# A change to a kernel

A Trainium2 kernel in raw Bass. Each change is traced through the code before it is run; then its result is given, and at the end why.

## The inputs

From the reference program:

~~~python
D_MODEL = 1024
BATCH = 1
SEQ = 512
DEPTH = 1
DEC_BATCH = 8
DEC_SEQ = 8
PAST_LEN = 4096
PAGE_SIZE = 128
D_LRU = D_MODEL // 2
D_RET = D_MODEL - D_LRU
N_LRU_BLOCKS = 8
LRU_BLOCK = D_LRU // N_LRU_BLOCKS
CONV_W = 4
LRU_C = 8.0
N_RET_HEADS = 4
RET_DK = D_RET // N_RET_HEADS
RET_DV = D_RET // N_RET_HEADS
D_QK = N_RET_HEADS * RET_DK
RET_CHUNK = 128
ROPE_BASE = 10000.0
D_IN_PROJ = 2 * D_LRU + 2 * D_QK + 2 * D_RET
SPLITS = (D_LRU, 2 * D_LRU, 2 * D_LRU + D_QK, 2 * D_LRU + 2 * D_QK, 2 * D_LRU + 2 * D_QK + D_RET)
N_EXPERT_GROUPS = 4
EXPERTS_PER_GROUP = 4
N_EXPERTS = N_EXPERT_GROUPS * EXPERTS_PER_GROUP
TOP_K_IN_GROUP = 2
D_EXPERT = 256
NORM_EPS = 1e-6
GN_EPS = 1e-5
kernel_name = 'hymba_rglru_retention_hmoe_step'
F32 = jnp.float32
~~~

The reference program's inputs, by name, type and shape:

~~~text
x_prompt: float32 [1, 512, 1024]
x_sample: float32 [8, 8, 1024]
state_conv: float32 [1, 8, 3, 512]
state_lru: float32 [1, 8, 512]
state_ret: float32 [1, 8, 4, 128, 128]
c_prompt: float32 [1, 1024]
c_sample: float32 [8, 1024]
w_mod: float32 [1, 1024, 6144]
b_mod: float32 [1, 6144]
norm_pre_mix: float32 [1, 1024]
norm_post_mix: float32 [1, 1024]
norm_pre_ffn: float32 [1, 1024]
norm_post_ffn: float32 [1, 1024]
w_in: float32 [1, 1024, 3072]
conv_w: float32 [1, 4, 512]
conv_b: float32 [1, 512]
w_rgate: float32 [1, 8, 64, 64]
b_rgate: float32 [1, 8, 64]
w_igate: float32 [1, 8, 64, 64]
b_igate: float32 [1, 8, 64]
lru_lambda: float32 [1, 512]
ret_gn_w: float32 [1, 512]
w_out: float32 [1, 1024, 1024]
w_router_group: float32 [1, 1024, 4]
b_router_group: float32 [1, 4]
w_router_expert: float32 [1, 1024, 16]
b_router_expert: float32 [1, 16]
w_exp_gate: float32 [1, 16, 1024, 256]
w_exp_up: float32 [1, 16, 1024, 256]
w_exp_down: float32 [1, 16, 256, 1024]
~~~

## The kernel

This version passes the check below. Parts that the changes do not touch are left out, as marked.

~~~python
import math
from contextlib import ExitStack
import numpy as np
import concourse.bass as bass
from concourse import mybir
ALU = mybir.AluOpType
# ... lines 7 to 12 stand in the diff
DB, DT = 8, 8
NS = DB * DT
NTOK = SEQ + NS
KT = D // P
DL = 512
MT = DL // P
CONVW = 4
NH = 4
DK = 128
PAST = 4096
NE = 16
NG = 4
EPG = 4
FE = 256
FT = FE // P
NORM_EPS = 1e-6
GN_EPS = 1e-5
TILES = SEQ // P + 1
SROWS = NS
# ... lines 32 to 37 stand in the diff
GAMMA_STEP = [math.exp(DT * g) for g in LOG_G]
C_ID = 0
C_MP = C_ID + P
C_MS = C_MP + P
C_COS = C_MS + NS
C_SIN = C_COS + TILES * 64
C_DQ = C_SIN + TILES * 64
# ... lines 45 to 51 stand in the diff
    c[:, C_ID:C_ID + P] = np.eye(P)
    c[:, C_MP:C_MP + P] = i[:, None] <= i[None, :]
    s = np.arange(NS)
# ... lines 55 to 57 left out
    inv = np.float32(10000.0) ** (-np.arange(half, dtype=np.float32) / np.float32(half))
    for t in range(TILES):
        pos = (t * P + i if t < TILES - 1 else PAST + i % DT).astype(np.float32)
        ang = (pos[:, None] * inv[None, :].astype(np.float32)).astype(np.float32)
        c[:, C_COS + t * 64:C_COS + (t + 1) * 64] = np.cos(ang.astype(np.float64))
        c[:, C_SIN + t * 64:C_SIN + (t + 1) * 64] = np.sin(ang.astype(np.float64))
    for h in range(NH):
        c[:, C_DQ + h] = np.exp((i + 1) * LOG_G[h]) * DK ** -0.5
        c[:, C_DQ + NH + h] = np.exp((i % DT + 1) * LOG_G[h]) * DK ** -0.5
        c[:, C_DK + h] = np.exp(-(i + 1) * LOG_G[h])
        c[:, C_DK + NH + h] = np.exp(-(i % DT + 1) * LOG_G[h])
# ... lines 69 to 77 stand in the diff
    out += [("in", 1, 0), ("in", 1, 1)] + [("mod", 2, k) for k in range(KT)]
    out += [("in", c, h) for c in range(2, 6) for h in range(2)]
    out += [("out", n, h) for n in range(2) for h in range(2)]
    for e in range(NE):
        out += [("wg", e, 0), ("wu", e, 0), ("wd", e, 0)]
    return out
def used_up(piece):
    kind, a, b = piece
    if kind == "mod":
        return {0: 0, 1: 10, 2: 30}[a] + b
    if kind == "in":
# ... lines 89 to 95 stand in the diff
    slot, before, nth = {}, {}, {}
    for p in weight_pieces():
        s = min(range(SLOTS), key=lambda j: held[j][0])
        slot[p], before[p] = s, held[s][1]
        uses[s] += 1
        nth[p] = uses[s]
        held[s] = (used_up(p), p)
    return slot, before, nth
def build(nc, x_prompt, x_sample, state_conv, state_lru, state_ret, c_prompt, c_sample, w_mod, b_mod,
          norm_pre_mix, norm_post_mix, norm_pre_ffn, norm_post_ffn, w_in, conv_w, conv_b, w_rgate,
          b_rgate, w_igate, b_igate, lru_lambda, ret_gn_w, w_out, w_router_group, b_router_group,
          w_router_expert, b_router_expert, w_exp_gate, w_exp_up, w_exp_down, consts,
          y_prompt, y_sample, conv_prompt, lru_prompt, ret_prompt, conv_sample, lru_sample,
# ... lines 109 to 119 stand in the diff
        ring = sb("ring", [P, SLOTS, SLOT])
        hy = sb("hy", [P, MT, NTOK])
        outbT = sb("outbT", [P, NH, NTOK])
        rowsT = sb("rowsT", [P, 416])
        con = sb("con", [P, NCONST])
        modT = sb("modT", [P, 4, 4, 32])
        wgate = sb("wgate", [P, 2, MT, 64])
        gnw = sb("gnw", [P, DL])
        wrt = sb("wrt", [P, KT, NG + NE])
        brt = sb("brt", [P, NG + NE])
        ss = sb("ss", [P, 4, TILES, 2])
        softp = sb("softp", [P, 8, MT])
        gst = sb("gst", [P, NH, 6])
        gmv = sb("gmv", [P, NH, 2])
        grs = sb("grs", [P, NH])
# ... lines 135 to 140 stand in the diff
        arena = sb("arena", [P, 14336])
        def region(at, *dims):
            v = arena[:, at:at + int(np.prod(dims))]
            if len(dims) == 2:
                v = v.rearrange("p (a b) -> p a b", b=dims[1])
            return v
        xn = region(0, TILES, D)
        bm = region(5120, NMOD, 512)
        nm = region(6656, NMOD, 512)
        crow = hy[0:32, 0:2, :].rearrange("p a b -> p (a b)")[:, 0:D]
        par = hy[0:8, 2, 0:DL]
        srow = hy[0:32, 3, 0:DL]
        xr = [region(8192 + i * XRW, XRW) for i in range(2)]
        xc = [region(9408 + i * NTOK, NTOK) for i in range(2)]
        ge = [region(10560 + i * NTOK, NTOK) for i in range(2)]
        R, I, Q = (region(11712 + i * NTOK, NTOK) for i in range(3))
        A = region(13440, NTOK)
        Z = ge[1]
        qs, ks, tB, tS, kr1, vv1, gg1, kr0, vv0, gg0, qr, S, qT, kT, sm, ob = (
            region(i * 512, 512) for i in range(16))
        kr, vv, gg = [kr0, kr1], [vv0, vv1], [gg0, gg1]
        s0 = [region(0, DB, DK), region(1024, DB, DK)]
        vblk = region(2048, DB, DK)
        tab = {n: region(8192 + i * D, D)
               for i, n in enumerate(("g1p", "g1s", "a2p", "a2s", "s2p", "s2s"))}
        tab["g2p"], tab["g2s"] = tab["a2p"], tab["a2s"]
        t1 = region(3072, D)
        u2 = [region(4096, D), region(5120, D)]
        junk = region(6144, D)
        Y = region(0, TILES, D)
# ... lines 171 to 181 stand in the diff
        cT = rowsT[:, 0:256].rearrange("p (k r) -> p k r", r=32)
        parT = rowsT[:, 256:288].rearrange("p (m r) -> p m r", r=8)
# ... lines 184 to 192 left out
        landed = [sem(f"landed{i}") for i in range(SLOTS)]
# ... lines 194 to 248 left out
        s_x1 = sem("s_x1")
        s_xsq = sem("s_xsq")
        s_u2 = sem("s_u2")
        s_u2T = sem("s_u2T")
        s_u2Te = sem("s_u2Te")
        s_rtr = sem("s_rtr")
        s_lg = sem("s_lg")
# ... lines 256 to 261 stand in the diff
        s_hTp = sem("s_hTp")
        s_hTe = sem("s_hTe")
        s_dn = sem("s_dn")
        s_y = sem("s_y")
        s_fsq = sem("s_fsq")
        s_g2 = sem("s_g2")
        s_fin = sem("s_fin")
        s_store = sem("s_store")
# ... lines 270 to 275 stand in the diff
        s_dev = sem("s_dev")
        s_msum = sem("s_msum")
# ... lines 278 to 283 left out
        used = {}
        for p in weight_pieces():
            kind, a, b = p
            if kind == "mod":
                used[p] = (s_mod, KT * a + b + 1)
            elif kind == "in":
                used[p] = (s_xr, MT * (a + 1)) if a < 2 else (s_proj, 4 * (TILES - 1) + a - 1)
# ... lines 291 to 299 stand in the diff
        def spread(eng, parts, done):
            for name, k in parts:
                eng.dma_start(tab[name + "p"], mod_rows_dram[0:1, k * D:(k + 1) * D]
                              .to_broadcast([P, D])).then_inc(done, 16)
                for b in range(DB):
                    eng.dma_start(tab[name + "s"][b * DT:(b + 1) * DT, :],
# ... lines 306 to 314 stand in the diff
                dst = ring[:, slot[p], :]
                if kind == "mod":
                    src = w_mod[0, b * P:(b + 1) * P, a * 2048:(a + 1) * 2048]
                elif kind in ("in", "out"):
                    w = w_in if kind == "in" else w_out
                    src = w[0, b * 4 * P:(b + 1) * 4 * P, a * 512:(a + 1) * 512].rearrange(
                        "(k p) n -> p k n", p=P)
                    dst = dst.rearrange("p (k n) -> p k n", n=512)
                elif kind == "wd":
                    src = w_exp_down[0, a].rearrange("(k p) n -> p k n", p=P)
                    dst = dst.rearrange("p (k n) -> p k n", n=D)
                else:
                    w = w_exp_gate if kind == "wg" else w_exp_up
# ... lines 328 to 333 stand in the diff
            pool.memset(ss[:], 1.0).then_inc(s_zero, 1)
            pool.memset(eps[:, 0:1], NORM_EPS).then_inc(s_zero, 1)
# ... lines 336 to 354 left out
            for j in range(4):
                pool.dma_start(bm[32 * j:32 * j + 32, :, :],
                               b_mod.rearrange("a (g j n) -> a g j n", g=NMOD, j=4)[:, :, j, :]
                               .to_broadcast([32, NMOD, 512])).then_inc(s_bm, 16)
            for gq, j0, w in ((0, 2, norm_pre_mix), (1, 0, norm_post_mix), (2, 0, norm_pre_ffn),
                              (2, 2, norm_post_ffn)):
                for j in range(2):
                    q0 = 32 * (j0 + j)
                    pool.dma_start(nm[q0:q0 + 32, gq, :], w[0:1, j * 512:(j + 1) * 512]
                                   .to_broadcast([32, 512])).then_inc(s_bm, 16)
            for gi, w in enumerate((w_rgate, w_igate)):
                wv = w[0].rearrange("(m a) j k -> a j m k", a=2)
                for a in range(2):
                    pool.dma_start(wgate[64 * a:64 * a + 64, gi, :, :], wv[a]).then_inc(s_wg, 16)
            pool.dma_start(gnw[:], ret_gn_w.to_broadcast([P, DL])).then_inc(s_misc, 16)
# ... lines 370 to 373 left out
            pool.dma_start(brt[:, 0:NG], b_router_group.to_broadcast([P, NG])).then_inc(s_misc, 16)
            pool.dma_start(brt[:, NG:], b_router_expert.to_broadcast([P, NE])).then_inc(s_misc, 16)
# ... lines 376 to 395 left out
            for h in range(NH):
# ... lines 397 to 408 left out
                pool.tensor_tensor(
                    out=vblk[0:NS], in0=vv[0][0:NS, None, h * DK:(h + 1) * DK].to_broadcast([NS, DB, DK]),
                    in1=con[0:NS, C_BM:C_BM + DB].unsqueeze(2).to_broadcast([NS, DB, DK]),
# ... lines 412 to 416 left out
            pool.wait_ge(s_snew, 2 * NH)
            pool.dma_start(ret_sample[0, :, NH - 1].rearrange("b k e -> k b e"),
# ... lines 419 to 424 stand in the diff
        def _(pe):
            def mm(out, lhsT, rhs, first, last):
                return nc.tensor.matmul(out, lhsT, rhs, start=first, stop=last)
            def turn(out, src):
                return nc.tensor.transpose(out, src, ident[0:src.shape[0], 0:src.shape[0]])
# ... lines 430 to 432 left out
            for k in range(KT):
                turn(bank[0][:, 32 * k:32 * k + 32], crow[:, k * P:(k + 1) * P])
            for m in range(MT):
                turn(bank[0][:, 256 + 8 * m:264 + 8 * m], par[:, m * P:(m + 1) * P])
            for m in range(MT):
                last = turn(bank[0][:, 288 + 32 * m:320 + 32 * m], srow[:, m * P:(m + 1) * P])
# ... lines 439 to 614 left out
            for t in range(TILES + 1):
                steps = [lambda: turn_qk(t - 1), lambda: scores(t - 1), lambda: outputs(t - 1),
# ... lines 617 to 626 left out
            def out_proj(t):
# ... lines 628 to 631 left out
                if t >= 2:
                    pe.wait_ge(s_x1, t - 1)
                for c in range(2):
                    for k in range(KT):
                        w = weights(pe, ("out", c, k // 4)).rearrange("p (k n) -> p k n", n=512)
                        src = hy[:, k] if k < MT else outbT[:, k - MT]
# ... lines 638 to 640 left out
            def turn_u2(t):
                n = rows(t)
                pe.wait_ge(s_u2, t + 1)
                if t == 0:
                    pe.wait_ge(s_snew, 2 * NH)
                else:
                    pe.wait_ge(s_u2Te, 2 * t)
                for hf in range(2):
                    for k in range(4):
                        last = turn(bank[4 + hf][:, k * P:k * P + n],
                                    u2[t % 2][0:n, (4 * hf + k) * P:(4 * hf + k + 1) * P])
                    last.then_inc(s_u2T, 1)
                pe.wait_ge(s_u2Te, 2 * t + 2)
# ... lines 654 to 656 left out
                else:
                    pe.wait_ge(s_lg, t)
                for k in range(KT):
                    last = mm(bank[6][0:n, 0:NG + NE], uT[:, k, t * P:t * P + n], wrt[:, k, :],
                              k == 0, k == KT - 1)
                last.then_inc(s_rtr, 1)
            for t in range(TILES + 1):
                if t < TILES:
# ... lines 665 to 712 stand in the diff
                return nc.scalar.activation(out, src, func, **kw).then_inc(done, 1)
            act.dma_start(x[:, 0:TILES - 1, :], x_prompt[0].rearrange("(t p) d -> p t d", p=P))\
# ... lines 715 to 717 left out
            act.dma_start(con[:], consts).then_inc(s_con, 16)
            act.wait_ge(s_c, 32)
            f(crow, crow, ACT.Silu, s_silu)
            act.wait_ge(s_zero, 4)
            act.wait_ge(s_x, 32)
            for t in range(TILES):
                n = rows(t)
# ... lines 725 to 788 left out
            def take(t, c):
                n = rows(t)
                kind = NH * (t == TILES - 1)
                act.wait_ge(s_proj, 4 * t + c + 1)
                if c < 2:
                    dst, col = ((qs, C_DQ), (ks, C_DK))[c]
# ... lines 795 to 850 left out
            def square_x(t):
                n = rows(t)
                act.wait_ge(s_x1, t + 1)
                f(junk[0:n], x[0:n, t], ACT.Square, s_xsq, accum_out=ss[0:n, 2, t, 0:1])
                act.wait_ge(s_xsq, t + 1)
                f(ss[0:n, 2, t, 0:1], ss[0:n, 2, t, 0:1], ACT.Sqrt, s_x1rms, scale=1.0 / D,
                  bias=eps[0:n, 0:1])
            def take_u2T(t):
                n = rows(t)
                for hf in range(2):
                    act.wait_ge(s_u2T, 2 * t + hf + 1)
                    f(uT[:, 4 * hf:4 * hf + 4, t * P:t * P + n],
                      bank[4 + hf][:].rearrange("p (k i) -> p k i", i=P)[:, :, 0:n], ACT.Copy,
                      s_u2Te)
            for t in range(TILES + 1):
# ... lines 866 to 904 stand in the diff
            v = nc.vector
            count = [0]
            def link(ins):
                count[0] += 1
                ins.then_inc(s_vec, 1)
                dve.wait_ge(s_vec, count[0])
# ... lines 911 to 923 left out
            v.tensor_scalar(softp[:, 2], softp[:, 1], 1.0, None, ALU.add).then_inc(s_spin, 1)
# ... lines 925 to 936 left out
            def mod_rows(gq, b):
# ... lines 938 to 942 left out
                dve.wait_ge(s_mod, KT * (gq + 1))
# ... lines 944 to 950 left out
            for k in range(1, KT, 2):
                if k == 7:
                    dve.wait_ge(s_uTp, 8)
                v.tensor_scalar(uT[:, k, 0:SEQ], bank[k % 7 + 1][:],
                                modT[:, k % 4, 2 + k // 4, 0:1], modT[:, k % 4, k // 4, 0:1],
                                ALU.mult, ALU.add).then_inc(s_uTd, 1)
# ... lines 957 to 989 left out
            def rg_lru(m):
# ... lines 991 to 1007 left out
                v.tensor_tensor_scan(hy[:, m], A, I, 0.0, ALU.mult, ALU.add).then_inc(s_lru, 1)
# ... lines 1009 to 1031 left out
            def rotate(t, c):
                n = rows(t)
                src, dst = ((qs, qr), (ks, kr[t % 2]))[c]
# ... lines 1035 to 1053 left out
                v.tensor_tensor(out=halves(dst)[:, :, 1], in0=halves(dst)[:, :, 1],
                                in1=halves(tB)[:, :, 1], op=ALU.add).then_inc(s_rot, 1)
# ... lines 1056 to 1065 left out
            def advance(t):
                dve.wait_ge(s_kv, t + 1)
                dve.wait_ge(s_o, t + 1)
                if t == 0:
                    src = bank[5]
                else:
                    link(v.tensor_tensor(out=tS, in0=S, in1=bank[5][:], op=ALU.add))
                    src = tS
# ... lines 1074 to 1130 left out
            def after_mixer(t):
# ... lines 1132 to 1144 left out
                v.tensor_tensor(out=x[0:n, t], in0=x[0:n, t], in1=t1[0:n], op=ALU.add)\
                    .then_inc(s_x1, 1)
                dve.wait_ge(s_x1rms, t + 1)
# ... lines 1148 to 1153 stand in the diff
                v.tensor_tensor(out=u2[t % 2][0:n], in0=u2[t % 2][0:n],
                                in1=tab["s2" + tag(t)][0:n], op=ALU.add).then_inc(s_u2, 1)
            def take_logits(t):
                n = rows(t)
# ... lines 1158 to 1163 stand in the diff
                if t < TILES:
                    after_mixer(t)
                if t:
                    take_logits(t - 1)
            dve.wait_ge(s_lg, TILES)
            T5 = [P, TILES, NG]
            lg, le = logit[:, :, 0:NG], logit[:, :, NG:]
            rev = con[:, C_REV:C_REV + NG][:, None, :].to_broadcast(T5)
            def tt(out, a, b, op):
                link(v.tensor_tensor(out=out, in0=a, in1=b, op=op))
            def first_max(src, top, onehot):
                link(v.tensor_reduce(out=top, in_=src, axis=AX.X, op=ALU.max))
                tt(onehot, src, top.unsqueeze(2).to_broadcast(T5), ALU.is_equal)
                tt(onehot, onehot, rev, ALU.mult)
# ... lines 1178 to 1183 stand in the diff
                tt(rsel, le.rearrange("p t (g e) -> p t g e", e=EPG)[:, :, :, e], rgrp, ALU.mult)
                link(v.tensor_reduce(out=rin[:, :, e], in_=rsel, axis=AX.X, op=ALU.add))
            first_max(rin, rm1, roh1)
            link(v.tensor_scalar(rsel, roh1, -3.0e38, None, ALU.mult))
            link(v.tensor_scalar(rin2, roh1, -1.0, 1.0, ALU.mult, ALU.add))
            tt(rin2, rin2, rin, ALU.mult)
# ... lines 1190 to 1236 stand in the diff
                link(v.reciprocal(ss[0:n, 3, t, 0:1], ss[0:n, 3, t, 0:1]))
                if t == 0:
                    dve.wait_ge(s_g2, 16 * 9)
                link(v.scalar_tensor_tensor(
                    out=Y[0:n, t], in0=Y[0:n, t], scalar=ss[0:n, 3, t, 0:1],
                    in1=tab["g2" + tag(t)][0:n], op0=ALU.mult, op1=ALU.mult))
                v.tensor_tensor(out=x[0:n, t], in0=x[0:n, t], in1=Y[0:n, t], op=ALU.add)\
                    .then_inc(s_fin, 1)
_INS = ['x_prompt', 'x_sample', 'state_conv', 'state_lru', 'state_ret', 'c_prompt', 'c_sample',
# ... lines 1246 to 1248 left out
        'w_exp_gate', 'w_exp_up', 'w_exp_down']
# ... lines 1250 to 1262 left out
    for i, shape in enumerate(_OUTS):
# ... lines 1264 to 1267 left out
~~~

## The check

Each version is built for the chip and then run in the instruction-level simulator with its race detector on. The run must end, and the outputs must be finite and agree with the reference within bounds. A version can fail by a data race, a semaphore race, a deadlock, NaN or inf, wrong values, a read of memory that it has not written, or a refusal by the build. The simulator fills memory that was never written with NaN and refuses most reads of bytes that still belong to an earlier tile.

## Change 1, to the kernel above

~~~diff
--- before.py
+++ after.py
@@ -7,6 +7,9 @@
 ACT = mybir.ActivationFunctionType
 AX = mybir.AxisListType
 F32 = mybir.dt.float32
+F16 = mybir.dt.float16
+I32 = mybir.dt.int32
+U32 = mybir.dt.uint32
 P = 128
 D = 1024
 SEQ = 512
@@ -32,6 +35,8 @@
 XRW = 3 + SEQ + DB * (3 + DT)
 NMOD = 3
 SLOTS = 9
+CAPACITY = P
+AHEAD = 3
 SLOT = 2048
 LOG_G = [math.log1p(-(2.0 ** (-5.0 - h))) for h in range(NH)]
 GAMMA_CHUNK = [math.exp(P * g) for g in LOG_G]
@@ -45,7 +50,14 @@
 C_DK = C_DQ + 2 * NH
 C_BM = C_DK + 2 * NH
 C_REV = C_BM + DB
-NCONST = C_REV + NG
+C_TRI = C_REV + NG
+C_IOTA = C_TRI + P
+C_TOK = C_IOTA + P
+C_VALID = C_TOK + TILES
+C_BASE = C_VALID + TILES
+NCONST = C_BASE + NE
+def rows(t):
+    return P if t < TILES - 1 else SROWS
 def shape_constants():
     c = np.zeros((P, NCONST), np.float32)
     i = np.arange(P)
@@ -69,9 +81,13 @@
     for b in range(DB):
         c[b * DT:(b + 1) * DT, C_BM + b] = 1.0
     c[:, C_REV:C_REV + NG] = NG - np.arange(NG)
+    c[:, C_TRI:C_TRI + P] = i[:, None] < i[None, :]
+    c[:, C_IOTA:C_IOTA + P] = 1 + i
+    for t in range(TILES):
+        c[:, C_TOK + t] = t * P + i
+        c[:, C_VALID + t] = i < rows(t)
+    c[:, C_BASE:C_BASE + NE] = P * np.arange(NE)
     return c
-def rows(t):
-    return P if t < TILES - 1 else SROWS
 def weight_pieces():
     out = [("mod", 0, k) for k in range(KT)]
     out += [("in", 0, 0), ("in", 0, 1)] + [("mod", 1, k) for k in range(KT)]
@@ -89,7 +105,7 @@
         return {0: 15.5, 1: 35.5}.get(a, 50 + a)
     if kind == "out":
         return 60
-    return 70 + a + (0.5 if kind == "wd" else 0)
+    return 70 + a + (1.5 if kind == "wd" else 0)
 def place_pieces():
     held = [(-1 + s * 0.01, None) for s in range(SLOTS)]
     uses = [0] * SLOTS
@@ -109,11 +125,13 @@
           ret_sample):
     slot, before, nth = place_pieces()
     with ExitStack() as ctx:
-        def sb(name, shape):
-            return ctx.enter_context(nc.sbuf_tensor(name, shape, F32))
+        def sb(name, shape, dt=F32):
+            return ctx.enter_context(nc.sbuf_tensor(name, shape, dt))
         def sem(name):
             return ctx.enter_context(nc.semaphore(name))
         mod_rows_dram = nc.dram_tensor("mod_rows_dram", (1 + DB, 6 * D), F32, kind="Internal").ap()
+        u2_dram = nc.dram_tensor("u2_dram", (NTOK, D), F32, kind="Internal").ap()
+        slots_dram = nc.dram_tensor("slots_dram", (NE * P, D), F32, kind="Internal").ap()
         bank = [ctx.enter_context(nc.psum_tensor(f"bank{i}", [P, 512], F32)) for i in range(8)]
         x = sb("x", [P, TILES, D])
         uT = sb("uT", [P, KT, NTOK])
@@ -135,6 +153,13 @@
         tails = sb("tails", [P, MT, 36])
         logit = sb("logit", [P, TILES, NG + NE])
         gates = sb("gates", [P, TILES, NE])
+        tri = sb("tri", [P, P], F16)
+        ones = sb("ones", [P, P], F16)
+        tok = sb("tok", [P, TILES], F16)
+        sel = sb("sel", [P, TILES, NE], F16)
+        over = sb("over", [P, 1], I32)
+        slot_tok = sb("slot_tok", [P, NE], U32)
+        tok_slot = sb("tok_slot", [P, 2, TILES], U32)
         tailrow = sb("tailrow", [36, DL])
         rtb = sb("rtb", [P, 168])
         eps = sb("eps", [P, 2])
@@ -171,11 +196,22 @@
         hb = [region(5120 + i * FE, FE) for i in range(2)]
         hg = [region(5632 + i * FE, FE) for i in range(2)]
         hT = [region(6144 + i * FE, FE) for i in range(2)]
-        yj = region(6656, D)
+        xg = [region(i * D, D) for i in range(2)]
+        xgT = [region(2048 + i * D, KT, P) for i in range(2)]
+        eo = [region(6656 + i * D, D) for i in range(2)]
+        hit = [arena[:, 8704 + i * 320:8704 + (i + 1) * 320].bitcast(F16)
+               .rearrange("p (t s) -> p t s", s=P) for i in range(2)]
+        og = [[region(5120 + (2 * i + k) * D, D) for k in range(2)] for i in range(2)]
+        yj = region(9216, D)
         gx = rtb[:, 0:25].rearrange("p (t g) -> p t g", g=5)
         rtop, rtmp, rm1, rm2 = (rtb[:, 25 + 5 * i:30 + 5 * i] for i in range(4))
         rgrp, rsel, rin, rin2, roh1, roh2 = (
             rtb[:, 48 + 20 * i:68 + 20 * i].rearrange("p (t g) -> p t g", g=NG) for i in range(6))
+        oh = [region(13200 + i * TILES * NE, TILES, NE) for i in range(2)]
+        rank, rank1, place = (region(13200 + i * TILES * NE, TILES, NE) for i in range(2, 5))
+        count1 = region(13600, 1)
+        gcol = region(13640, TILES, 1)
+        slotf = region(13616, TILES)
         ident = con[:, C_ID:C_ID + P]
         cosv = con[:, C_COS:C_COS + TILES * 64].rearrange("p (t d) -> p t d", d=64)
         sinv = con[:, C_SIN:C_SIN + TILES * 64].rearrange("p (t d) -> p t d", d=64)
@@ -256,6 +292,31 @@
         s_gexp = sem("s_gexp")
         s_gin = sem("s_gin")
         s_gates = sem("s_gates")
+        s_u2st = [sem("s_u2st0"), sem("s_u2st1")]
+        s_half = sem("s_half")
+        s_rsel = sem("s_rsel")
+        s_rank = sem("s_rank")
+        s_over = sem("s_over")
+        s_hit = sem("s_hit")
+        s_tokn = sem("s_tokn")
+        s_idx = sem("s_idx")
+        s_xg = [sem("s_xg0"), sem("s_xg1")]
+        s_xgT = sem("s_xgT")
+        s_xgTa = sem("s_xgTa")
+        s_xgTd = sem("s_xgTd")
+        s_in = sem("s_in")
+        s_hs = sem("s_hs")
+        s_hm = sem("s_hm")
+        s_ht = sem("s_ht")
+        s_hte = sem("s_hte")
+        s_down = sem("s_down")
+        s_eoa = sem("s_eoa")
+        s_eod = sem("s_eod")
+        s_ost = [sem("s_ost0"), sem("s_ost1")]
+        s_place = sem("s_place")
+        s_og = [sem("s_og0"), sem("s_og1")]
+        s_f = sem("s_f")
+        s_fw = sem("s_fw")
         s_h1 = sem("s_h1")
         s_h1e = sem("s_h1e")
         s_h2 = sem("s_h2")
@@ -270,6 +331,10 @@
         s_ssto = sem("s_ssto")
         s_yout = sem("s_yout")
         s_tl = sem("s_tl")
+        s_fb = sem("s_fb")
+        s_sp = sem("s_sp")
+        s_hit0 = sem("s_hit0")
+        s_gcol = sem("s_gcol")
         s_xrms = sem("s_xrms")
         s_root = sem("s_root")
         s_var = sem("s_var")
@@ -291,9 +356,13 @@
             elif kind == "out":
                 used[p] = (s_out, TILES)
             elif kind in ("wg", "wu"):
-                used[p] = (s_h1, TILES * (a + 1))
+                used[p] = (s_in, a + 1)
             else:
-                used[p] = (s_dn, TILES * (a + 1))
+                used[p] = (s_down, a + 1)
+        expert_pieces = [p for p in weight_pieces() if p[0] in ("wg", "wu", "wd")]
+        early = [p for p in expert_pieces if before[p][0] not in ("wg", "wu", "wd")]
+        late = expert_pieces[len(early):]
+        assert early == expert_pieces[:SLOTS]
         def weights(eng, piece):
             eng.wait_ge(landed[slot[piece]], 16 * nth[piece])
             return ring[:, slot[piece], :]
@@ -306,9 +375,12 @@
                                   mod_rows_dram[1 + b:2 + b, k * D:(k + 1) * D]
                                   .to_broadcast([DT, D])).then_inc(done, 16)
         block = ctx.enter_context(nc.Block())
+        def overflow(eng):
+            eng.wait_ge(s_over, 1)
+            return eng.value_load(over[0:1, 0:1], min_val=0, max_val=1) > 0
         @block.sync
         def _(sp):
-            for p in weight_pieces():
+            def load(p):
                 kind, a, b = p
                 if before[p] is not None:
                     sp.wait_ge(*used[before[p]])
@@ -328,6 +400,21 @@
                     src = w[0, a].rearrange("(k p) n -> p k n", p=P)
                     dst = dst.rearrange("p (k n) -> p k n", n=FE)
                 sp.dma_start(dst, src).then_inc(landed[slot[p]], 16)
+            for p in weight_pieces():
+                if p not in late:
+                    load(p)
+            with sp.If(overflow(sp)):
+                for p in early:
+                    sp.wait_ge(landed[slot[p]], 16 * nth[p])
+                with sp.Fori(0, NE) as e:
+                    sp.wait_ge(s_y, e * TILES)
+                    for j, (w, n) in enumerate(((w_exp_gate, FE), (w_exp_up, FE), (w_exp_down, D))):
+                        sp.dma_start(ring[:, j, :].rearrange("p (k n) -> p k n", n=n),
+                                     w[0, bass.ds(e, 1)].rearrange("a (k p) n -> p (a k) n", p=P))\
+                            .then_inc(s_fw, 16)
+            with sp.Else():
+                for p in late:
+                    load(p)
         @block.gpsimd
         def _(pool):
             pool.memset(hy[0:32, 0:2, :], 0.0).then_inc(s_zero, 1)
@@ -419,6 +506,32 @@
                            s0[(NH - 1) % 2]).then_inc(s_ssto, 16)
             pool.wait_ge(s_u2, TILES)
             spread(pool, (("g2", 5),), s_g2)
+            for k in range(2):
+                pool.wait_ge(s_u2st[k], 16 * ((TILES + 1 - k) // 2))
+            with pool.If(overflow(pool)):
+                pool.nop()
+            with pool.Else():
+                for e in range(NE):
+                    pool.wait_ge(s_idx, e + 1)
+                    if e >= 2:
+                        pool.wait_ge(s_xgT, e - 1)
+                    pool.indirect_dma_start(
+                        out=xg[e % 2], out_offset=None, in_=u2_dram,
+                        in_offset=bass.IndirectOffsetOnAxis(ap=slot_tok[:, e:e + 1], axis=0))\
+                        .then_inc(s_xg[e % 2], 16)
+                pool.wait_ge(s_place, 1)
+                for k in range(2):
+                    pool.wait_ge(s_ost[k], 16 * NE // 2)
+                for t in range(TILES):
+                    n = rows(t)
+                    if t >= 2:
+                        pool.wait_ge(s_f, t - 1)
+                    for k in range(2):
+                        pool.indirect_dma_start(
+                            out=og[t % 2][k][0:n], out_offset=None, in_=slots_dram,
+                            in_offset=bass.IndirectOffsetOnAxis(ap=tok_slot[0:n, k, t:t + 1],
+                                                                axis=0))\
+                            .then_inc(s_og[t % 2], 16)
             pool.wait_ge(s_store, 16 * 5)
             pool.wait_ge(s_ssto, 16 * NH)
         @block.tensor
@@ -665,48 +778,107 @@
                     out_proj(t)
                 if t:
                     turn_u2(t - 1)
-            def expert_in(i):
-                e, t = divmod(i, TILES)
-                n = rows(t)
-                wg = weights(pe, ("wg", e, 0)).rearrange("p (k n) -> p k n", n=FE)
-                wu = weights(pe, ("wu", e, 0)).rearrange("p (k n) -> p k n", n=FE)
-                if i < 2:
-                    pe.wait_ge(s_x1, TILES)
-                else:
-                    pe.wait_ge(s_h2, i - 1)
-                for j, w in enumerate((wg, wu)):
+            pe.wait_ge(s_rsel, 1)
+            pe.wait_ge(s_half, 3)
+            pe.wait_ge(s_x1, TILES)
+            pe.wait_ge(s_u2Te, 2 * TILES)
+            pe.wait_ge(s_lg, TILES)
+            for t in range(TILES):
+                for j in range(t + 1):
+                    mm(bank[7][:, t * NE:(t + 1) * NE], tri[:] if j == t else ones[:], sel[:, j],
+                       j == 0, j == t)
+            for j in range(TILES):
+                last = mm(bank[7][:, TILES * NE:(TILES + 1) * NE], ones[:], sel[:, j], j == 0,
+                          j == TILES - 1)
+            last.then_inc(s_rank, 1)
+            with pe.If(overflow(pe)):
+                wg = ring[:, 0, :].rearrange("p (k n) -> p k n", n=FE)
+                wu = ring[:, 1, :].rearrange("p (k n) -> p k n", n=FE)
+                wd = ring[:, 2, :].rearrange("p (k n) -> p k n", n=D)
+                with pe.Fori(0, NE) as e:
+                    pe.wait_ge(s_fw, (e + 1) * 48)
+                    for t in range(TILES):
+                        n = rows(t)
+                        pe.wait_ge(s_h2, e * TILES + t)
+                        for j, w in enumerate((wg, wu)):
+                            for k in range(KT):
+                                last = mm(bank[0][0:n, j * FE:(j + 1) * FE],
+                                          uT[:, k, t * P:t * P + n], w[:, k, :], k == 0,
+                                          k == KT - 1)
+                        last.then_inc(s_h1, 1)
+                        pe.wait_ge(s_h2, e * TILES + t + 1)
+                        for k in range(FT):
+                            last = turn(bank[2][:, k * P:(k + 1) * P],
+                                        hg[0][:, k * P:(k + 1) * P])
+                        last.then_inc(s_hTp, 1)
+                        pe.wait_ge(s_hTe, e * TILES + t + 1)
+                        pe.wait_ge(s_y, e * TILES + t)
+                        for c in range(2):
+                            for k in range(FT):
+                                last = mm(bank[4 + c][0:n, :], hT[0][:, k * P:k * P + n],
+                                          wd[:, k, c * 512:(c + 1) * 512], k == 0, k == FT - 1)
+                        last.then_inc(s_dn, 1)
+            with pe.Else():
+                def slot_tokens(e):
+                    pe.wait_ge(s_hit, e + 1)
+                    if e >= 1:
+                        pe.wait_ge(s_idx, e)
+                    for t in range(TILES):
+                        last = mm(bank[7][:, 128:129], hit[e % 2][:, t, :], tok[:, t:t + 1],
+                                  t == 0, t == TILES - 1)
+                    last.then_inc(s_tokn, 1)
+                def turn_input(e):
+                    pe.wait_ge(s_xg[e % 2], 16 * (e // 2 + 1))
+                    if e >= 1:
+                        pe.wait_ge(s_xgTa, e)
+                        pe.wait_ge(s_xgTd, e)
                     for k in range(KT):
-                        last = mm(bank[i % 2][0:n, j * FE:(j + 1) * FE], uT[:, k, t * P:t * P + n],
-                                  w[:, k, :], k == 0, k == KT - 1)
-                last.then_inc(s_h1, 1)
-            def expert_out(i):
-                e, t = divmod(i, TILES)
-                n = rows(t)
-                wd = weights(pe, ("wd", e, 0)).rearrange("p (k n) -> p k n", n=D)
-                pe.wait_ge(s_h2, i + 1)
-                if i >= 1:
-                    pe.wait_ge(s_hTe, i)
-                else:
-                    pe.wait_ge(s_x1, TILES)
-                for k in range(FT):
-                    last = turn(bank[2][:, k * P:k * P + n], hg[i % 2][0:n, k * P:(k + 1) * P])
-                last.then_inc(s_hTp, 1)
-                pe.wait_ge(s_hTe, i + 1)
-                if i >= 2:
-                    pe.wait_ge(s_y, i - 1)
-                elif i == 0:
-                    pe.wait_ge(s_lg, TILES)
-                    pe.wait_ge(s_u2Te, 2 * TILES)
-                for c in range(2):
+                        last = turn(bank[2 + k // 4][:, (k % 4) * P:(k % 4 + 1) * P],
+                                    xg[e % 2][:, k * P:(k + 1) * P])
+                    last.then_inc(s_xgT, 1)
+                def expert_in(e):
+                    wg = weights(pe, ("wg", e, 0)).rearrange("p (k n) -> p k n", n=FE)
+                    wu = weights(pe, ("wu", e, 0)).rearrange("p (k n) -> p k n", n=FE)
+                    pe.wait_ge(s_xgTa, e + 1)
+                    pe.wait_ge(s_xgTd, e + 1)
+                    if e >= 2:
+                        pe.wait_ge(s_hm, e - 1)
+                    for j, w in enumerate((wg, wu)):
+                        for k in range(KT):
+                            last = mm(bank[e % 2][:, j * FE:(j + 1) * FE], xgT[e % 2][:, k, :],
+                                      w[:, k, :], k == 0, k == KT - 1)
+                    last.then_inc(s_in, 1)
+                def turn_hidden(e):
+                    pe.wait_ge(s_hm, e + 1)
+                    if e >= 1:
+                        pe.wait_ge(s_hte, e)
                     for k in range(FT):
-                        last = mm(bank[4 + 2 * (i % 2) + c][0:n, :], hT[i % 2][:, k * P:k * P + n],
-                                  wd[:, k, c * 512:(c + 1) * 512], k == 0, k == FT - 1)
-                last.then_inc(s_dn, 1)
-            for i in range(NE * TILES + 1):
-                if i < NE * TILES:
-                    expert_in(i)
-                if i:
-                    expert_out(i - 1)
+                        last = turn(bank[6][:, k * P:(k + 1) * P], hg[e % 2][:, k * P:(k + 1) * P])
+                    last.then_inc(s_ht, 1)
+                def expert_out(e):
+                    wd = weights(pe, ("wd", e, 0)).rearrange("p (k n) -> p k n", n=D)
+                    pe.wait_ge(s_hte, e + 1)
+                    if e >= 1:
+                        pe.wait_ge(s_eoa, e)
+                        pe.wait_ge(s_eod, e)
+                    for c in range(2):
+                        for k in range(FT):
+                            last = mm(bank[4 + c][:], hT[e % 2][:, k * P:(k + 1) * P],
+                                      wd[:, k, c * 512:(c + 1) * 512], k == 0, k == FT - 1)
+                    last.then_inc(s_down, 1)
+                for e in range(AHEAD):
+                    slot_tokens(e)
+                turn_input(0)
+                for e in range(NE):
+                    expert_in(e)
+                    if e + AHEAD < NE:
+                        slot_tokens(e + AHEAD)
+                    if e:
+                        expert_out(e - 1)
+                    if e + 1 < NE:
+                        turn_input(e + 1)
+                    turn_hidden(e)
+                expert_out(NE - 1)
         @block.scalar
         def _(act):
             def f(out, src, func, done, **kw):
@@ -866,39 +1038,80 @@
                 if t < TILES:
                     square_m(t)
                     square_x(t)
+                    act.wait_ge(s_u2, t + 1)
+                    act.dma_start(u2_dram[t * P:t * P + rows(t), :], u2[t % 2][0:rows(t)])\
+                        .then_inc(s_u2st[t % 2], 16)
                 if t:
                     take_u2T(t - 1)
             act.wait_ge(s_gin, 1)
             f(gx[:, :, 0:NG], gx[:, :, 0:NG], ACT.Exp, s_gexp)
             act.wait_ge(s_gin, 2)
             f(gx[:, :, 4:5], gx[:, :, 4:5], ACT.Exp, s_gexp)
-            for i in range(NE * TILES + 1):
-                if i < NE * TILES:
-                    n = rows(i % TILES)
-                    act.wait_ge(s_h1, i + 1)
-                    if i >= 2:
-                        act.wait_ge(s_h2, i - 1)
-                    f(hb[i % 2][0:n], bank[i % 2][0:n, 0:FE], ACT.Silu, s_h1e)
-                if i:
-                    n = rows((i - 1) % TILES)
-                    act.wait_ge(s_hTp, i)
-                    if i >= 3:
-                        act.wait_ge(s_dn, i - 2)
-                    f(hT[(i - 1) % 2].rearrange("p (k i) -> p k i", i=P)[:, :, 0:n],
-                      bank[2][:, 0:FE].rearrange("p (k i) -> p k i", i=P)[:, :, 0:n], ACT.Copy,
-                      s_hTe)
-            act.wait_ge(s_y, NE * TILES)
+            for k in range(2):
+                act.wait_ge(s_u2st[k], 16 * ((TILES + 1 - k) // 2))
+            with act.If(overflow(act)):
+                with act.Fori(0, NE) as e:
+                    for t in range(TILES):
+                        n = rows(t)
+                        act.wait_ge(s_h1, e * TILES + t + 1)
+                        f(hb[0][0:n], bank[0][0:n, 0:FE], ACT.Silu, s_h1e)
+                        act.wait_ge(s_hTp, e * TILES + t + 1)
+                        act.wait_ge(s_dn, e * TILES + t)
+                        f(hT[0].rearrange("p (k i) -> p k i", i=P)[:, :, 0:n],
+                          bank[2][:, 0:FE].rearrange("p (k i) -> p k i", i=P)[:, :, 0:n],
+                          ACT.Copy, s_hTe)
+            with act.Else():
+                def take_input(e):
+                    act.wait_ge(s_xgT, e + 1)
+                    if e >= 2:
+                        act.wait_ge(s_in, e - 1)
+                    f(xgT[e % 2][:, 0:4, :].rearrange("p k i -> p (k i)"), bank[2][:], ACT.Copy,
+                      s_xgTa)
+                def take_out(e):
+                    act.wait_ge(s_down, e + 1)
+                    if e >= 2:
+                        act.wait_ge(s_ost[e % 2], 16 * (e // 2))
+                    f(eo[e % 2][:, 0:512], bank[4][:], ACT.Copy, s_eoa)
+                def store_out(e):
+                    act.wait_ge(s_eoa, e + 1)
+                    act.wait_ge(s_eod, e + 1)
+                    act.dma_start(slots_dram[e * P:(e + 1) * P, :], eo[e % 2])\
+                        .then_inc(s_ost[e % 2], 16)
+                take_input(0)
+                for e in range(NE):
+                    act.wait_ge(s_in, e + 1)
+                    if e >= 2:
+                        act.wait_ge(s_hm, e - 1)
+                    f(hb[e % 2], bank[e % 2][:, 0:FE], ACT.Silu, s_hs)
+                    if e:
+                        take_out(e - 1)
+                    if e + 1 < NE:
+                        take_input(e + 1)
+                    act.wait_ge(s_ht, e + 1)
+                    if e >= 2:
+                        act.wait_ge(s_down, e - 1)
+                    f(hT[e % 2], bank[6][:, 0:FE], ACT.Copy, s_hte)
+                    if e:
+                        store_out(e - 1)
+                take_out(NE - 1)
+                store_out(NE - 1)
+            def store_y(t):
+                act.wait_ge(s_fin, t + 1)
+                dst = (y_prompt[0, t * P:(t + 1) * P, :] if t < TILES - 1
+                       else y_sample.rearrange("b t d -> (b t) d"))
+                act.dma_start(dst, x[0:rows(t), t, :]).then_inc(s_yout, 16)
             for t in range(TILES):
                 n = rows(t)
+                act.wait_ge(s_f, t + 1)
+                if t:
+                    act.wait_ge(s_fsq, t)
                 f(yj[0:n], Y[0:n, t], ACT.Square, s_fsq, accum_out=ss[0:n, 3, t, 0:1])
                 act.wait_ge(s_fsq, t + 1)
                 f(ss[0:n, 3, t, 0:1], ss[0:n, 3, t, 0:1], ACT.Sqrt, s_frms, scale=1.0 / D,
                   bias=eps[0:n, 0:1])
-            for t in range(TILES):
-                act.wait_ge(s_fin, t + 1)
-                dst = (y_prompt[0, t * P:(t + 1) * P, :] if t < TILES - 1
-                       else y_sample.rearrange("b t d -> (b t) d"))
-                act.dma_start(dst, x[0:rows(t), t, :]).then_inc(s_yout, 16)
+                if t:
+                    store_y(t - 1)
+            store_y(TILES - 1)
             act.wait_ge(s_yout, 16 * TILES)
         @block.vector
         def _(dve):
@@ -1148,6 +1361,7 @@
                 link(v.reciprocal(ss[0:n, 2, t, 0:1], ss[0:n, 2, t, 0:1]))
                 if t >= 2:
                     dve.wait_ge(s_u2T, 2 * (t - 1))
+                    dve.wait_ge(s_u2st[t % 2], 16 * (t // 2))
                 link(v.scalar_tensor_tensor(
                     out=u2[t % 2][0:n], in0=x[0:n, t], scalar=ss[0:n, 2, t, 0:1],
                     in1=tab["a2" + tag(t)][0:n], op0=ALU.mult, op1=ALU.mult))
@@ -1158,6 +1372,9 @@
                 dve.wait_ge(s_rtr, t + 1)
                 v.tensor_tensor(out=logit[0:n, t], in0=bank[6][0:n, 0:NG + NE], in1=brt[0:n],
                                 op=ALU.add).then_inc(s_lg, 1)
+            v.tensor_copy(tri[:], con[:, C_TRI:C_TRI + P]).then_inc(s_half, 1)
+            v.memset(ones[:], 1.0).then_inc(s_half, 1)
+            v.tensor_copy(tok[:], con[:, C_TOK:C_TOK + TILES]).then_inc(s_half, 1)
             v.memset(logit[:], 0.0).then_inc(s_tl, 1)
             dve.wait_ge(s_tl, 3 * MT + 1)
             for t in range(TILES + 1):
@@ -1178,6 +1395,7 @@
                 link(v.tensor_reduce(out=rtmp, in_=onehot, axis=AX.X, op=ALU.max))
                 tt(onehot, onehot, rtmp.unsqueeze(2).to_broadcast(T5), ALU.is_equal)
             first_max(lg, rtop, rgrp)
+            tt(rgrp, rgrp, con[:, C_VALID:C_VALID + TILES].unsqueeze(2).to_broadcast(T5), ALU.mult)
             v.tensor_tensor(out=gx[:, :, 0:NG], in0=lg, in1=rtop.unsqueeze(2).to_broadcast(T5),
                             op=ALU.subtract).then_inc(s_gin, 1)
             for e in range(EPG):
@@ -1190,47 +1408,121 @@
             tt(rin2, rin2, rsel, ALU.add)
             first_max(rin2, rm2, roh2)
             v.tensor_tensor(out=gx[:, :, 4], in0=rm2, in1=rm1, op=ALU.subtract).then_inc(s_gin, 1)
+            for k, r in enumerate((roh1, roh2)):
+                link(v.tensor_tensor(
+                    out=oh[k].rearrange("p t (g e) -> p t g e", e=EPG),
+                    in0=r[:, :, None, :].to_broadcast([P, TILES, NG, EPG]),
+                    in1=rgrp.unsqueeze(3).to_broadcast([P, TILES, NG, EPG]), op=ALU.mult))
+            v.tensor_tensor(out=sel[:], in0=oh[0], in1=oh[1], op=ALU.add).then_inc(s_rsel, 1)
             dve.wait_ge(s_gexp, 2)
             link(v.tensor_reduce(out=rtop, in_=gx[:, :, 0:NG], axis=AX.X, op=ALU.add))
             link(v.tensor_scalar(rtmp, gx[:, :, 4], 1.0, None, ALU.add))
             tt(rtmp, rtmp, rtop, ALU.mult)
             link(v.reciprocal(rm1, rtmp))
             tt(rm2, gx[:, :, 4], rm1, ALU.mult)
-            tt(roh1, roh1, rm1.unsqueeze(2).to_broadcast(T5), ALU.mult)
-            tt(roh2, roh2, rm2.unsqueeze(2).to_broadcast(T5), ALU.mult)
-            tt(roh1, roh1, roh2, ALU.add)
-            gv = gates[:].rearrange("p t (g e) -> p t g e", e=EPG)
-            for gi in range(NG):
-                last = v.tensor_tensor(out=gv[:, :, gi, :], in0=roh1,
-                                       in1=rgrp[:, :, gi:gi + 1].to_broadcast([P, TILES, EPG]),
-                                       op=ALU.mult)
-            last.then_inc(s_gates, 1)
-            dve.wait_ge(s_gates, 1)
-            for i in range(NE * TILES + 1):
-                if i < NE * TILES:
-                    e, t = divmod(i, TILES)
+            dve.wait_ge(s_rank, 1)
+            link(v.tensor_reduce(out=count1, in_=bank[7][:, TILES * NE:(TILES + 1) * NE], axis=AX.X,
+                                 op=ALU.max))
+            v.tensor_scalar(over[:], count1, float(CAPACITY), None, ALU.is_gt).then_inc(s_over, 1)
+            for k in range(2):
+                dve.wait_ge(s_u2st[k], 16 * ((TILES + 1 - k) // 2))
+            with dve.If(overflow(dve)):
+                gv = lambda r: r.rearrange("p t (g e) -> p (t g) e", e=EPG)
+                w16 = lambda w: w.unsqueeze(2).to_broadcast([P, TILES, NE])
+                v.tensor_tensor(out=oh[0], in0=oh[0], in1=w16(rm1), op=ALU.mult).then_inc(s_fb, 1)
+                v.tensor_tensor(out=oh[1], in0=oh[1], in1=w16(rm2), op=ALU.mult).then_inc(s_fb, 1)
+                dve.wait_ge(s_fb, 2)
+                v.tensor_tensor(out=gates[:], in0=oh[0], in1=oh[1], op=ALU.add).then_inc(s_fb, 1)
+                v.memset(Y.rearrange("p t d -> p (t d)"), 0.0).then_inc(s_fb, 1)
+                dve.wait_ge(s_fb, 4)
+                with dve.Fori(0, NE) as e:
+                    dve.wait_ge(s_h2, e * TILES)
+                    v.tensor_copy(gcol, gates[:, :, bass.ds(e, 1)]).then_inc(s_gcol, 1)
+                    dve.wait_ge(s_gcol, e + 1)
+                    for t in range(TILES):
+                        n = rows(t)
+                        dve.wait_ge(s_h1e, e * TILES + t + 1)
+                        dve.wait_ge(s_hTp, e * TILES + t)
+                        v.scalar_tensor_tensor(out=hg[0][0:n], in0=hb[0][0:n],
+                                               scalar=gcol[0:n, t, 0:1],
+                                               in1=bank[0][0:n, FE:2 * FE], op0=ALU.mult,
+                                               op1=ALU.mult).then_inc(s_h2, 1)
+                        dve.wait_ge(s_dn, e * TILES + t + 1)
+                        dve.wait_ge(s_y, e * TILES)
+                        for c in range(2):
+                            o = Y[0:n, t, c * 512:(c + 1) * 512]
+                            last = v.tensor_tensor(out=o, in0=o, in1=bank[4 + c][0:n], op=ALU.add)
+                        last.then_inc(s_y, 1)
+                dve.wait_ge(s_y, NE * TILES)
+                dve.engine_nop().then_inc(s_f, TILES)
+            with dve.Else():
+                steps = [0]
+                def then(ins):
+                    steps[0] += 1
+                    ins.then_inc(s_sp, 1)
+                    dve.wait_ge(s_sp, steps[0])
+                ranks = bank[7][:, 0:TILES * NE].rearrange("p (t e) -> p t e", e=NE)
+                then(v.scalar_tensor_tensor(out=rank1.rearrange("p t e -> p (t e)"),
+                                            in0=bank[7][:, 0:TILES * NE], scalar=1.0,
+                                            in1=sel[:].rearrange("p t e -> p (t e)"), op0=ALU.add,
+                                            op1=ALU.mult))
+                v.tensor_tensor(out=place, in0=ranks, in1=con[:, None, C_BASE:C_BASE + NE]
+                                .to_broadcast([P, TILES, NE]), op=ALU.add).then_inc(s_hit0, 1)
+                dve.wait_ge(s_hit0, 1)
+                def hits(e):
+                    if e >= 2:
+                        dve.wait_ge(s_tokn, e - 1)
+                    shape = [P, TILES, P]
+                    v.tensor_tensor(out=hit[e % 2],
+                                    in0=con[:, None, C_IOTA:C_IOTA + P].to_broadcast(shape),
+                                    in1=rank1[:, :, e:e + 1].to_broadcast(shape),
+                                    op=ALU.is_equal).then_inc(s_hit, 1)
+                def numbers(e):
+                    dve.wait_ge(s_tokn, e + 1)
+                    v.tensor_copy(slot_tok[:, e:e + 1], bank[7][:, 128:129]).then_inc(s_idx, 1)
+                def take_input(e):
+                    dve.wait_ge(s_xgT, e + 1)
+                    if e >= 2:
+                        dve.wait_ge(s_in, e - 1)
+                    v.tensor_copy(xgT[e % 2][:, 4:8, :].rearrange("p k i -> p (k i)"), bank[3][:])\
+                        .then_inc(s_xgTd, 1)
+                def take_out(e):
+                    dve.wait_ge(s_down, e + 1)
+                    if e >= 2:
+                        dve.wait_ge(s_ost[e % 2], 16 * (e // 2))
+                    v.tensor_copy(eo[e % 2][:, 512:1024], bank[5][:]).then_inc(s_eod, 1)
+                for e in range(AHEAD):
+                    hits(e)
+                    numbers(e)
+                for k in range(2):
+                    then(v.tensor_tensor(out=oh[k], in0=oh[k], in1=place, op=ALU.mult))
+                    then(v.tensor_reduce(out=slotf, in_=oh[k], axis=AX.X, op=ALU.add))
+                    last = v.tensor_copy(tok_slot[:, k], slotf)
+                    then(last) if k == 0 else last.then_inc(s_place, 1)
+                take_input(0)
+                for e in range(NE):
+                    if e + AHEAD < NE:
+                        hits(e + AHEAD)
+                    dve.wait_ge(s_hs, e + 1)
+                    if e >= 2:
+                        dve.wait_ge(s_ht, e - 1)
+                    v.tensor_tensor(out=hg[e % 2], in0=hb[e % 2], in1=bank[e % 2][:, FE:2 * FE],
+                                    op=ALU.mult).then_inc(s_hm, 1)
+                    if e + AHEAD < NE:
+                        numbers(e + AHEAD)
+                    if e:
+                        take_out(e - 1)
+                    if e + 1 < NE:
+                        take_input(e + 1)
+                take_out(NE - 1)
+                for t in range(TILES):
                     n = rows(t)
-                    dve.wait_ge(s_h1e, i + 1)
-                    if i >= 2:
-                        dve.wait_ge(s_hTp, i - 1)
-                    v.scalar_tensor_tensor(out=hg[i % 2][0:n], in0=hb[i % 2][0:n],
-                                           scalar=gates[0:n, t, e:e + 1],
-                                           in1=bank[i % 2][0:n, FE:2 * FE], op0=ALU.mult,
-                                           op1=ALU.mult).then_inc(s_h2, 1)
-                if i:
-                    e, t = divmod(i - 1, TILES)
-                    n = rows(t)
-                    dve.wait_ge(s_dn, i)
-                    if e:
-                        dve.wait_ge(s_y, i - TILES)
-                    for c in range(2):
-                        o = Y[0:n, t, c * 512:(c + 1) * 512]
-                        src = bank[4 + 2 * ((i - 1) % 2) + c][0:n]
-                        if e == 0:
-                            last = v.tensor_copy(o, src)
-                        else:
-                            last = v.tensor_tensor(out=o, in0=o, in1=src, op=ALU.add)
-                    last.then_inc(s_y, 1)
+                    dve.wait_ge(s_og[t % 2], 32 * (t // 2 + 1))
+                    then(v.tensor_scalar(Y[0:n, t], og[t % 2][0][0:n], rm1[0:n, t:t + 1], None,
+                                         ALU.mult))
+                    v.scalar_tensor_tensor(out=Y[0:n, t], in0=og[t % 2][1][0:n],
+                                           scalar=rm2[0:n, t:t + 1], in1=Y[0:n, t], op0=ALU.mult,
+                                           op1=ALU.add).then_inc(s_f, 1)
             for t in range(TILES):
                 n = rows(t)
                 dve.wait_ge(s_frms, t + 1)
~~~

### Trace

1. Hunks in order.
 - Constants: C_TRI, C_IOTA, C_TOK, C_VALID, C_BASE are added; `rows` moves up; the release key of `wd` becomes 71.5+a.
 - Memory: new DRAM `u2_dram`, `slots_dram`; new SBUF `tri, ones, tok, sel, over, slot_tok, tok_slot`; arena views `xg, xgT, eo, hit, og, yj, oh, rank1, place, count1, gcol, slotf`.
 - About 37 semaphores; `used` for expert pieces now names `s_in`/`s_down`; `early`/`late` lists.
 - Sync: late loads sit in an Else, with a looped fallback in the If. Pool: gathers into `xg` and `og`.
 - PE: ranks in bank 7, then the fallback or the gathered experts on banks 0-7. ACT: u2 stores, copies, slot stores, output stores moved into the tail loop.
 - DVE: one-hots, overflow flag, hits, indices, copies, final combine.

2. SBUF space, in bytes. x 20480, uT 18432, ring 73728, hy and outbT 18432, rowsT 1664. con is (988+282)*4 = 5080. modT, wgate, gnw 6144; wrt through grs 1152; tails, logit, gates 1296. The new small tiles take 790, tailrow, rtb and eps 2728, arena 57344. The sum is 207270. The Trainium skill gives about 208 KiB usable, 212992, so it fits. The last arena view, gcol, ends at 13645, below 14336.

3. Rank arithmetic. `tri[p,i] = p < i`, so `mm(..., tri, sel[:, t])` counts earlier tokens of the tile, and `ones` adds whole earlier tiles. `rank1 = (rank+1)*sel` and iota is 1+i, so `hit` is 1 exactly at the token's slot. `tok` reaches 639, exact in fp16. The matmul operands pair fp16 with fp16 and accumulate in fp32 PSUM. Can rows 64-127 of tile 4 be picked? `tt(rgrp, rgrp, con[:, C_VALID...])` zeroes them and `oh` follows. An empty slot yields token 0, whose row of `u2_dram` is written. An unused slot is therefore finite and never combined.

4. Bank 7 accumulation. Each group's start clears written-bits for the whole bank while data remain (the Trainium skill's PSUM page). The six rank groups run one after another, so none is open when the next clears. Slot columns at 128 leave columns 0:96 intact. Could DVE read ranks while PE writes column 128? `slot_tokens(0)` waits `s_hit` 1, and DVE issues `hits(0)` only after the `s_sp` and `s_hit0` waits on `rank1` and `place`. Later, `slot_tokens(e)` waits `s_idx, e`. Ordered by bank.

5. The u2 stores. ACT waits `s_u2, t+1`, then stores. DVE at t=2 waits `s_u2st[0]` 16, at t=3 `s_u2st[1]` 16, at t=4 `s_u2st[0]` 32: each count is the number of same-parity stores so far. Deadlock? At t=2 ACT needs `after_mixer(2)`, which needs `s_u2T` 2 from `turn_u2(0)`; PE finishes that in its trip 1 with ACT's `take_u2T(0)`, already done in ACT's trip 1. PE's `out_proj(2)` comes next and needs nothing from ACT's store. No cycle. Totals waited: k=0 48 for three stores, k=1 32 for two.

6. Gathers. For e=0,1 pool waits `s_idx` 1,2; at e=2 also `s_xgT` 1; at e=15 `s_xgT` 14, so `xg[1]` has been transposed for e=13. PE waits `s_xg[e%2]` 16*(e//2+1). One DMA per parity is in flight, so only its full count meets the wait. Does `xg[1]` (1024:2048) overwrite `s0[1]` while its last state store reads it? Pool's visible `s_ssto` wait is at the end. Old `Y` covered the same words and DVE wrote them; the lines that order that store lie among those left out, and the removed lines hold no `s_ssto` wait. Any such order reaching DVE before the experts reaches pool through `s_idx`. No printed line shows a fault.

7. Expert pipeline, e=0: PE runs `slot_tokens` 0-2, `turn_input(0)`, then `expert_in(0)` after ACT and DVE copy banks 2 and 3. ACT's Silu reads bank 0, and DVE's `hm` reads it only after `s_hs`. PE `slot_tokens(3)` needs `s_hit` 4, which DVE issued at the head of trip 0, and `s_idx` 3, already there. `turn_input(1)` needs `s_xgTa`/`s_xgTd` 1, then `turn_hidden(0)` needs `s_hm` 1.
 Middle, e=7: `expert_in` waits `s_hm` 6, so bank 1 from e=5 is free. `expert_out(6)` waits `s_hte` 7 and `s_eoa`/`s_eod` 6, set in trip 6. ACT `take_out(6)` waits `s_ost[0]` 48, three stores, for e=0,2,4. DVE `numbers(10)` waits `s_tokn` 11, which PE issues right after `expert_in(7)`.
 Last: trip 15 has no further hits; `expert_out(15)`, `take_out(15)` and `store_out(15)` follow. Every wait points to an earlier trip or to an earlier position of this one, so the loop advances.

8. Buffers in that loop. `hb` is guarded by `s_hm, e-1`, `hg` by `s_ht, e-1`, `hT` by `s_down, e-1`, `xgT` by `s_in, e-1`, `hit` by `s_tokn, e-1`. Each is the completion count of the use two trips before. `hb` and `hg` also cover old `u2[1]`, and both engines wait for all `s_u2st` before branching.

9. Weight ring. The first nine expert pieces replace pieces with keys at most 60, so the assertion holds. Late releases run wu0, wg0, wg1, wu1, wd0, wg2, wu2, wd1, and so on. wu3 waits `s_in` 1; wu4 waits `s_down` 1. PE does `expert_out(0)` in trip 1 and needs wu4 in trip 4. wd5 waits `s_in` 4 and is needed after `expert_in(6)`. No stall cycle.

10. Combine. `og` (5120:9216) overlays hb, hg, hT, eo and hit. Pool waits `s_place` and both `s_ost` at 128, eight stores each, which follow all those uses. DVE waits `s_og` 32 per tile of a parity: 32, 32, 64, 64, 96. Pool at t=2 waits `s_f` 1. Every slot row is written, since `eo` is stored with all 128 rows. `yj` 9216:10240 meets `hit[1]` only in 9216:9344, read by PE before `s_f`; it ends where g2 begins. `Y` overlays xg and xgT after the last store. `tok_slot` holds rank+128*expert, at most 2047. Closed by the `s_ost` and `s_f` waits.

11. Fallback, should a count exceed 128. SP waits `s_y` e*5 before reusing ring slots 0-2, PE waits `s_fw` 48*(e+1), DVE clears `Y` first, and each bank use is serial through `s_h2`, `s_hTe`, `s_y`. hg rows 64-127 at t=4 hold tile 3's finite rows, and the copy to `hT` keeps only n columns. `s_f` gets 5 at once. Neither branch uses `link`, so `count` agrees afterwards. All five engines wait `s_over` before loading the flag.

12. Operand legality. `rank1` and `place` each take one PSUM input. The `oh` products have three free dimensions, within three 3-D patterns. Pool touches no PSUM. All PSUM destinations are matmuls or transposes of 4-byte data. Whether each engine's `value_load`, `If` and `bitcast` build is not stated by the Trainium skill; nothing printed contradicts it.

13. Weighing. No step reached a fault. The riskiest new access is the `xg` gather over old state buffers; its index reads, slot reuse and landing are closed by `pool.wait_ge(s_idx, e + 1)`, `s_xgT` and `s_xg`. The residual doubt is the hidden `s_ssto` order and builder support for the branches. The forecast is that it passes.

Verdict before the run: it passes the check (chance of passing: 75 in 100).

### Result

The version passed the check.

## Why change 1 passed

A near version failed with a semaphore race:

~~~text
SemaphoreRace: DVE (I-3898) waits for semaphore $183 s_u2st >= 16, which can be met by Activation (I-2885) (incremented it to 16) and also by Activation (I-2898) (incremented it to 32): on hardware the wait may pass after either.
~~~

From that version to this one:

~~~diff
--- before.py
+++ after.py
@@ -293,5 +293,5 @@
         s_gin = sem("s_gin")
         s_gates = sem("s_gates")
-        s_u2st = sem("s_u2st")
+        s_u2st = [sem("s_u2st0"), sem("s_u2st1")]
         s_half = sem("s_half")
         s_rsel = sem("s_rsel")
@@ -507,5 +507,6 @@
             pool.wait_ge(s_u2, TILES)
             spread(pool, (("g2", 5),), s_g2)
-            pool.wait_ge(s_u2st, 16 * TILES)
+            for k in range(2):
+                pool.wait_ge(s_u2st[k], 16 * ((TILES + 1 - k) // 2))
             with pool.If(overflow(pool)):
                 pool.nop()
@@ -808,6 +809,6 @@
                         pe.wait_ge(s_h2, e * TILES + t + 1)
                         for k in range(FT):
-                            last = turn(bank[2][:, k * P:k * P + n],
-                                        hg[0][0:n, k * P:(k + 1) * P])
+                            last = turn(bank[2][:, k * P:(k + 1) * P],
+                                        hg[0][:, k * P:(k + 1) * P])
                         last.then_inc(s_hTp, 1)
                         pe.wait_ge(s_hTe, e * TILES + t + 1)
@@ -1040,5 +1041,5 @@
                     act.wait_ge(s_u2, t + 1)
                     act.dma_start(u2_dram[t * P:t * P + rows(t), :], u2[t % 2][0:rows(t)])\
-                        .then_inc(s_u2st, 16)
+                        .then_inc(s_u2st[t % 2], 16)
                 if t:
                     take_u2T(t - 1)
@@ -1047,4 +1048,6 @@
             act.wait_ge(s_gin, 2)
             f(gx[:, :, 4:5], gx[:, :, 4:5], ACT.Exp, s_gexp)
+            for k in range(2):
+                act.wait_ge(s_u2st[k], 16 * ((TILES + 1 - k) // 2))
             with act.If(overflow(act)):
                 with act.Fori(0, NE) as e:
@@ -1359,5 +1362,5 @@
                 if t >= 2:
                     dve.wait_ge(s_u2T, 2 * (t - 1))
-                    dve.wait_ge(s_u2st, 16 * (t - 1))
+                    dve.wait_ge(s_u2st[t % 2], 16 * (t // 2))
                 link(v.scalar_tensor_tensor(
                     out=u2[t % 2][0:n], in0=x[0:n, t], scalar=ss[0:n, 2, t, 0:1],
@@ -1422,4 +1425,6 @@
                                  op=ALU.max))
             v.tensor_scalar(over[:], count1, float(CAPACITY), None, ALU.is_gt).then_inc(s_over, 1)
+            for k in range(2):
+                dve.wait_ge(s_u2st[k], 16 * ((TILES + 1 - k) // 2))
             with dve.If(overflow(dve)):
                 gv = lambda r: r.rearrange("p t (g e) -> p (t g) e", e=EPG)
~~~

The easiest place to break is the reuse of `u2[t % 2]` while ACT's store to `u2_dram` still reads it. The near version counted all five stores on one `s_u2st`, and DVE waited `16 * (t - 1)`, which is 16 only at t=2. By then DVE had raised `s_u2` for tiles 0 and 1, so both stores could be in flight. The message names that wait (I-3898) and two Activation increments, I-2885 to 16 and I-2898 to 32.

The rule comes from the message and from the Trainium skill's DMA page: engines finish independently, so a wait on a shared count can pass on another transfer's increments.

Here `.then_inc(s_u2st[t % 2], 16)` and `dve.wait_ge(s_u2st[t % 2], 16 * (t // 2))` give each buffer its own count. Store 2 needs `s_u2` at 3, which DVE raises only after waiting `s_u2st[0]` to 16. Store 4 likewise follows the wait for 32, and store 3 follows `s_u2st[1]` at 16. One store per semaphore is therefore in flight, and the later waits of 48 and 32 cover all stores. What the near version would write into `u2_dram` on a chip was not run.

The trace in hindsight. Step 5 is the deciding step: its parity counts (16, 16, 32; totals 48 and 32) are right, but it tests only for deadlock and never shows that one store per semaphore is in flight. Step 6 states that argument only for `s_xg`. Step 1's "About 37 semaphores" should be 33. Step 2 calls gcol the last arena view, which holds only among the new views: `tab["s2s"]` ends at 14336, exactly the arena's end, so the fit stands. Step 6 rests on left-out lines for `s_ssto`. Step 12 left builder support for the branches open; the result settles that this build accepts them.

To carry over. When DMA stores from a double buffer are counted, check at each wait how many transfers on that semaphore can be in flight; the Trainium skill's DMA page calls for one semaphore per in-flight slot, not one per stream.
